# Earlier starts across engines: input transposes, weight prefetch for the output projection, finer waits for the branch and gate phases, and a reordered turn of the post-mix rows

A Trainium2 kernel in raw Bass, reviewed for correctness before it was run.

## The reference

~~~python
import math
import jax, jax.numpy as jnp
from jax import lax
import numpy as np
D_MODEL = 2048
BATCH = 1
SEQ = 256
DEPTH = 1
HEAD_DIM = 64
N_HEADS = D_MODEL // 256
ATTN_WIDTH = N_HEADS * 2 * HEAD_DIM
POOL_WINDOWS = (2, 4, 8, 16)
N_POOL_GROUPS = len(POOL_WINDOWS)
POOL_WIDTH = D_MODEL // 2
POOL_GROUP_DIM = POOL_WIDTH // N_POOL_GROUPS
N_BRANCH = 2
IN_COLS = 3 * ATTN_WIDTH + POOL_WIDTH + N_BRANCH * D_MODEL
D_FF = (11 * D_MODEL // 4) // 128 * 128
CONV_WIDTH = 3
Q_BLOCK = 128
NORM_EPS = 1e-6
SUBLN_EPS = 1e-5
kernel_name = 'hybrid_diffattn_pool_convffn_block'
def rms_norm(x, g, eps=NORM_EPS):
    xf = x.astype(jnp.float32)
    y = xf * lax.rsqrt(jnp.mean(xf * xf, axis=-1, keepdims=True) + eps)
    return (y * g.astype(jnp.float32)).astype(x.dtype)
def alibi_slopes():
    return jnp.asarray(np.array([2.0 ** (-8.0 * (h + 1) / N_HEADS) for h in range(N_HEADS)], dtype=np.float32))
def diff_attention(q, k, v, lam, slopes):
    B, S = q.shape[0], q.shape[1]
    nb = S // Q_BLOCK
    q_blocks = q.reshape(B, nb, Q_BLOCK, N_HEADS, 2, HEAD_DIM).transpose(1, 0, 2, 3, 4, 5)
    starts = jnp.arange(nb, dtype=jnp.int32) * Q_BLOCK
    key_pos = jnp.arange(S, dtype=jnp.int32)
    scale = HEAD_DIM ** -0.5
    def one_block(args):
        qb, start = args
        s = jnp.einsum('bqhcd,bkhcd->bhcqk', qb, k).astype(jnp.float32) * scale
        q_pos = start + jnp.arange(Q_BLOCK, dtype=jnp.int32)
        dist = jnp.abs(q_pos[:, None] - key_pos[None, :]).astype(jnp.float32)
        s = s - slopes[None, :, None, None, None] * dist[None, None, None]
        p = jax.nn.softmax(s, axis=-1)
        a = p[:, :, 0] - lam * p[:, :, 1]
        return jnp.einsum('bhqk,bkhe->bqhe', a.astype(v.dtype), v)
    out = lax.map(one_block, (q_blocks, starts))
    return out.transpose(1, 0, 2, 3, 4).reshape(B, S, N_HEADS, 2 * HEAD_DIM)
def pool_mixer(p, pool_w, pool_scale):
    B, S, _ = p.shape
    pg = p.reshape(B, S, N_POOL_GROUPS, POOL_GROUP_DIM)
    pf = pg.astype(jnp.float32)
    csum = jnp.pad(jnp.cumsum(pf, axis=1), ((0, 0), (1, 0), (0, 0), (0, 0)))
    t = jnp.arange(S, dtype=jnp.int32)
    halves = jnp.asarray(np.array([w // 2 for w in POOL_WINDOWS], dtype=np.int32))
    lo = jnp.clip(t[None, :] - halves[:, None], 0, S)
    hi = jnp.clip(t[None, :] + halves[:, None], 0, S)
    cnt = (hi - lo).astype(jnp.float32)
    c_g = csum.transpose(2, 0, 1, 3)
    take = jax.vmap(lambda cg, idx: cg[:, idx])
    win_sum = take(c_g, hi) - take(c_g, lo)
    mean = win_sum / cnt[:, None, :, None]
    mixed = (mean.transpose(1, 2, 0, 3) - pf).astype(p.dtype)
    y = jnp.einsum('bsgc,gcd->bsgd', mixed, pool_w)
    y = y * pool_scale.reshape(N_POOL_GROUPS, POOL_GROUP_DIM)
    return y.reshape(B, S, POOL_WIDTH)
def depthwise_conv_centred(u, w, b):
    up = jnp.pad(u, ((0, 0), (1, 1), (0, 0)))
    return up[:, :-2] * w[0] + up[:, 1:-1] * w[1] + up[:, 2:] * w[2] + b
def setup_inputs(seed: int = 0) -> dict:
    key = jax.random.key(seed)
    ks = jax.random.split(key, 24)
    f = jnp.float32
    L = DEPTH
    def nrm(k, shape, s):
        return jax.random.normal(k, shape, f) * s
    return {
        'x': nrm(ks[0], (BATCH, SEQ, D_MODEL), 1.0),
        'g_pre_mix': 1.0 + nrm(ks[1], (L, D_MODEL), 0.02),
        'w_in': nrm(ks[2], (L, D_MODEL, IN_COLS), D_MODEL ** -0.5),
        'b_gate': nrm(ks[3], (L, N_BRANCH * D_MODEL), 0.02),
        'lambda_q1': nrm(ks[4], (L, HEAD_DIM), 0.1),
        'lambda_k1': nrm(ks[5], (L, HEAD_DIM), 0.1),
        'lambda_q2': nrm(ks[6], (L, HEAD_DIM), 0.1),
        'lambda_k2': nrm(ks[7], (L, HEAD_DIM), 0.1),
        'subln_gain': 1.0 + nrm(ks[8], (L, 2 * HEAD_DIM), 0.02),
        'w_attn_branch': nrm(ks[9], (L, ATTN_WIDTH, D_MODEL), ATTN_WIDTH ** -0.5),
        'pool_w': nrm(ks[10], (L, N_POOL_GROUPS, POOL_GROUP_DIM, POOL_GROUP_DIM), POOL_GROUP_DIM ** -0.5),
        'pool_scale': 1.0 + nrm(ks[11], (L, POOL_WIDTH), 0.02),
        'w_pool_branch': nrm(ks[12], (L, POOL_WIDTH, D_MODEL), POOL_WIDTH ** -0.5),
        'w_out': nrm(ks[13], (L, D_MODEL, D_MODEL), D_MODEL ** -0.5),
        'g_post_mix': 1.0 + nrm(ks[14], (L, D_MODEL), 0.02),
        'g_pre_ffn': 1.0 + nrm(ks[15], (L, D_MODEL), 0.02),
        'w_up': nrm(ks[16], (L, D_MODEL, 2 * D_FF), D_MODEL ** -0.5),
        'conv_w': nrm(ks[17], (L, CONV_WIDTH, 2 * D_FF), CONV_WIDTH ** -0.5),
        'conv_b': nrm(ks[18], (L, 2 * D_FF), 0.02),
        'w_down': nrm(ks[19], (L, D_FF, D_MODEL), D_FF ** -0.5),
        'g_post_ffn': 1.0 + nrm(ks[20], (L, D_MODEL), 0.02),
    }
def reference(x, g_pre_mix, w_in, b_gate, lambda_q1, lambda_k1, lambda_q2, lambda_k2, subln_gain,
              w_attn_branch, pool_w, pool_scale, w_pool_branch, w_out, g_post_mix,
              g_pre_ffn, w_up, conv_w, conv_b, w_down, g_post_ffn):
    B, S, D = x.shape
    slopes = alibi_slopes()
    splits = [ATTN_WIDTH, 2 * ATTN_WIDTH, 3 * ATTN_WIDTH, 3 * ATTN_WIDTH + POOL_WIDTH]
    for l in range(DEPTH):
        lambda_init = 0.8 - 0.6 * math.exp(-0.3 * l)
        h = rms_norm(x, g_pre_mix[l])
        z = h @ w_in[l]
        q, k, v, pz, gz = jnp.split(z, splits, axis=-1)
        q = q.reshape(B, S, N_HEADS, 2, HEAD_DIM)
        k = k.reshape(B, S, N_HEADS, 2, HEAD_DIM)
        v = v.reshape(B, S, N_HEADS, 2 * HEAD_DIM)
        lam = (jnp.exp(jnp.sum(lambda_q1[l].astype(jnp.float32) * lambda_k1[l].astype(jnp.float32)))
               - jnp.exp(jnp.sum(lambda_q2[l].astype(jnp.float32) * lambda_k2[l].astype(jnp.float32)))
               + lambda_init)
        o = diff_attention(q, k, v, lam, slopes)
        o = rms_norm(o, subln_gain[l], SUBLN_EPS) * (1.0 - lambda_init)
        y_attn = o.reshape(B, S, ATTN_WIDTH) @ w_attn_branch[l]
        y_pool = pool_mixer(pz, pool_w[l], pool_scale[l]) @ w_pool_branch[l]
        gates = jax.nn.sigmoid(gz + b_gate[l]).reshape(B, S, N_BRANCH, D)
        merged = gates[:, :, 0] * y_attn + gates[:, :, 1] * y_pool
        x = x + rms_norm(merged @ w_out[l], g_post_mix[l])
        h2 = rms_norm(x, g_pre_ffn[l])
        u = depthwise_conv_centred(h2 @ w_up[l], conv_w[l], conv_b[l])
        gate, val = jnp.split(u, 2, axis=-1)
        y = (jax.nn.gelu(gate) * val) @ w_down[l]
        x = x + rms_norm(y, g_post_ffn[l])
    return x
_drawn_inputs = setup_inputs
def setup_inputs(seed=0):
    import zlib
    import numpy as np
    out = dict(_drawn_inputs(seed))
    spreads = {}
    factors = {'b_gate': 8.0,
     'lambda_k1': 3.094,
     'lambda_q2': 3.257,
     'subln_gain': 4.823,
     'pool_scale': 4.654,
     'g_post_mix': 3.388,
     'g_pre_ffn': 3.308,
     'conv_b': 3.469,
     'g_post_ffn': 4.961}
    for name, (base, spread) in spreads.items():
        noise = np.random.default_rng([zlib.crc32(name.encode()), seed]).standard_normal(out[name].shape)
        drawn = base * np.exp(spread * noise) if base else spread * noise
        out[name] = __import__('jax').numpy.asarray(drawn.astype(out[name].dtype))
    for name, factor in factors.items():
        out[name] = (out[name] * factor).astype(out[name].dtype)
    return out
~~~

## The kernel before

This version passed the check below.

Parts that the change does not touch are left out, as marked.

~~~python
from contextlib import ExitStack
import math
import numpy as np
import concourse.bass as bass
from concourse import mybir
F32 = mybir.dt.float32
F32R = mybir.dt.float32r
ACT = mybir.ActivationFunctionType
ALU = mybir.AluOpType
AX = mybir.AxisListType
P = 128
D = 2048
S = 256
TT = S // P
KC = D // P
HEADS = 8
HD = 64
AW = HEADS * 2 * HD
AC = AW // P
PW = D // 2
PC = PW // P
WINDOWS = (2, 4, 8, 16)
PAD = max(WINDOWS) // 2
PROW = S + 2 * PAD
DFF = (11 * D // 4) // P * P
FC = DFF // P
EPS = 1e-6
SUBLN_EPS = 1e-5
SCALE = HD ** -0.5
LAMBDA_INIT = 0.8 - 0.6 * math.exp(0.0)
PIECE = 2048
SLOTS = 4
GK = PIECE // S
WB = 512
Q_P = 4
Q_V = Q_P + 2
Q_GATE = Q_V + 2
Q_BRANCH = Q_GATE + 8
Q_OUT = Q_BRANCH + 4
Q_UP = Q_OUT + KC // SLOTS
Q_DOWN = Q_UP + FC // 2
Q_END = Q_DOWN + FC // SLOTS
COL = {}
# ... lines 44 to 48 left out
NPAR = _at
C_ID, C_DIST, C_SLOPE = 0, P, P + TT * S
NCONST = C_SLOPE + HEADS
SEMAPHORES = (
# ... lines 53 to 68 left out
def build(nc, x, w_in, w_attn_branch, pool_w, w_pool_branch, w_out, w_up, w_down,
          g_post_mix, g_pre_ffn, g_post_ffn, lambdas, params, consts, invcnt, out):
    with ExitStack() as ctx:
# ... lines 72 to 90 left out
        R = sb("R", [P, 1, S])
# ... lines 92 to 99 left out
        U = place[0]
# ... lines 101 to 125 left out
        G = sb("G", [P, 2, S])
# ... lines 127 to 132 left out
        ps = ctx.enter_context(nc.psum_tensor("ps", [P, 8, WB], F32))
        sem = {n: ctx.enter_context(nc.semaphore(n)) for n in SEMAPHORES}
# ... lines 135 to 166 left out
        def _(sp):
            def columns(w, h, col):
                return w.rearrange("(h k p) n -> h p k n", p=P, k=GK)[h, :, :, bass.ds(col, S)]
            def load(slot, q, src, first=False):
# ... lines 171 to 173 left out
                sp.dma_start(w_raw[slot][:, :].rearrange("p (k n) -> p k n", n=n) if len(src.shape) == 3
                             else w_raw[slot][:, :], src).then_inc(w_loaded[slot], 16)
            x_v = x.rearrange("(u p) d -> p u d", p=P)
            def load_x(i):
                sp.dma_start(xs[:, :, WB * i:WB * (i + 1)], x_v[:, :, WB * i:WB * (i + 1)]).then_inc(sem[f"x_loaded{i}"], 16)
            load_x(0)
            first_half = w_raw[0][:, :].rearrange("p (a k n) -> p a k n", a=2, n=S)
# ... lines 181 to 188 left out
            load(3, 0, columns(w_in, 1, S), first=True)
            def in_quads(first, last, col0):
                with sp.Fori(first, last) as q:
                    c0 = sp.snap((q - first) * (2 * S) + col0)
# ... lines 193 to 197 left out
            sp.wait_ge(sem["x_squared"], TT)
            sp.wait_ge(sem["xT_lo"], KC)
            sp.dma_start(icnt[:, :, :, :].rearrange("p g o s -> p (g o s)"), invcnt).then_inc(sem["invcnt_loaded"], 16)
            sp.dma_start(pw[:, :, :, :].rearrange("p g k n -> p (g k) n"),
                         pool_w.rearrange("g (k p) n -> p (g k) n", p=P)).then_inc(sem["poolw_loaded"], 16)
            for q in range(Q_V, Q_GATE):
                for slot in range(SLOTS):
                    col = 2 * AW + WB * (q - Q_V)
                    load(slot, q, w_in.rearrange("(h k p) n -> h p k n", p=P, k=4)[slot, :, :, col:col + WB])
            in_quads(Q_GATE, Q_BRANCH, 3 * AW + PW)
            with sp.Fori(Q_BRANCH, Q_OUT) as q:
                c0 = sp.snap((q - Q_BRANCH) * (2 * S))
                c1 = sp.snap((q - Q_BRANCH) * (2 * S) + S)
                for slot in range(SLOTS):
                    load(slot, q, columns(w_pool_branch if slot % 2 else w_attn_branch, 0, c0 if slot < 2 else c1))
            def row_quads(w, first, last):
                with sp.Fori(first, last) as q:
                    rows = [sp.snap((q - first) * (SLOTS * P) + P * s) for s in range(SLOTS)]
                    for slot in range(SLOTS):
                        load(slot, q, w[bass.ds(rows[slot], P), :])
            for slot in range(SLOTS):
                load(slot, Q_OUT, w_out[P * slot:P * slot + P, :])
            sp.wait_ge(sem["merged_ready"], 8)
            sp.wait_ge(w_used[3], Q_OUT)
            sp.dma_start(xrow[:, :, :], x_v).then_inc(sem["xrow_loaded"], 16)
            sp.dma_start(grow[:, :], g_post_mix.to_broadcast([P, D])).then_inc(sem["grow_loaded"], 16)
            sp.dma_start(g2row[:, :], g_pre_ffn.to_broadcast([P, D])).then_inc(sem["g2row_loaded"], 16)
            with sp.Fori(Q_OUT + 1, Q_UP) as q:
                rows = [sp.snap((q - Q_OUT) * (SLOTS * P) + P * s) for s in range(SLOTS)]
                for slot in range(SLOTS):
                    load(slot, q, w_out[bass.ds(rows[slot], P), :])
            with sp.Fori(Q_UP, Q_DOWN) as q:
                c0 = sp.snap((q - Q_UP) * S)
                c1 = sp.snap((q - Q_UP) * S + DFF)
                for slot in range(SLOTS):
                    load(slot, q, columns(w_up, slot % 2, c0 if slot < 2 else c1))
            sp.wait_ge(sem["y_scaled"], 2 * SLOTS)
            sp.dma_start(grow[:, :], g_post_ffn.to_broadcast([P, D])).then_inc(sem["grow2_loaded"], 16)
            row_quads(w_down, Q_DOWN, Q_END)
            out_v = out.rearrange("(u p) d -> u p d", p=P)
            for u in range(TT):
                for b in range(4):
                    if b < 3:
                        sp.wait_ge(sem["out_ready"], 3 * u + b + 1)
                    else:
                        sp.wait_ge(sem["out_pool"], u + 1)
                    sp.dma_start(out_v[u, :, WB * b:WB * (b + 1)], xrow[:, u, WB * b:WB * (b + 1)]).then_inc(sem["out_stored"], 16)
            sp.wait_ge(sem["out_stored"], 16 * 4 * TT)
        @block.gpsimd
        def _(pool):
# ... lines 248 to 294 left out
            def gain_x1(u, b, name, count):
                pool.wait_ge(sem[name], count)
                cols = slice(WB * b, WB * (b + 1))
                nc.gpsimd.tensor_tensor(ybuf[:, u, cols], xrow[:, u, cols], g2row[:, cols], ALU.mult).then_inc(sem[f"x1g_ready{u}"], 1)
            power("y_var", 1, 4, 1, "y_rstd")
            pool.wait_ge(sem["g2row_loaded"], 16)
            for b in range(2):
                gain_x1(0, b, "x1_ready", b + 1)
# ... lines 303 to 309 left out
            for u in range(TT):
# ... lines 311 to 313 left out
                nc.gpsimd.tensor_tensor(xrow[:, u, WB * b:WB * (b + 1)], ybuf[:, u, WB * b:WB * (b + 1)],
                                        xrow[:, u, WB * b:WB * (b + 1)], ALU.add).then_inc(sem["out_pool"], 1)
        @block.scalar
        def _(act):
            def split_hi(slot, q, q1, d1):
                act.wait_ge(w_loaded[slot], d1)
                if not (isinstance(q, int) and q == 0):
                    act.wait_ge(w_used[slot], q)
                nc.scalar.activation(w_hi[slot][:, :], w_raw[slot][:, :], ACT.Copy).then_inc(w_hi_ready[slot], 1)
            def copy_half(g, slot, q1):
                act.wait_ge(w_used[slot], q1)
                nc.scalar.activation(tmp[g % 2][:, :, :], pair(g, 1), ACT.Copy).then_inc(half_copied[g], 1)
            act.dma_start(cst[:, :], consts).then_inc(sem["const_loaded"], 16)
            act.dma_start(par[:, :], params).then_inc(sem["par_loaded"], 16)
            act.dma_start(lamv[:, :, :, :].rearrange("p a b d -> p (a b d)"), lambdas.to_broadcast([P, 4 * HD])).then_inc(sem["lam_loaded"], 16)
            def turn_hi(c):
                act.wait_ge(sem["xT_turned"], c // 4 + 1)
                src = ps[:, turn_bank(c), (c % 2) * S:(c % 2 + 1) * S]
                nc.scalar.activation(xT[:, 0, c, :], src, ACT.Copy, scale=column("g_pre_mix", c)).then_inc(sem["xT_hi"], 1)
            act.wait_ge(sem["par_loaded"], 16)
            H = PIECE // 2
            for c in range(4):
                turn_hi(c)
            act.wait_ge(sem["first_loaded"], 16)
            nc.scalar.activation(w_hi[0][:, 0:H], w_raw[0][:, 0:H], ACT.Copy).then_inc(sem["first_w_hi"], 1)
            for c in range(4, 8):
                turn_hi(c)
            act.wait_ge(w_loaded[0], 16)
            nc.scalar.activation(w_hi[0][:, H:], w_raw[0][:, H:], ACT.Copy).then_inc(w_hi_ready[0], 1)
            for c in range(8, KC):
                turn_hi(c)
            def square_x(u):
                if u:
                    act.wait_ge(sem["x_squared"], u)
                nc.scalar.activation(junk[:, :], xs[:, u, :], ACT.Square, accum_out=ss[:, u:u + 1]).then_inc(sem["x_squared"], 1)
            square_x(0)
            split_hi(1, 0, 1, 16)
            square_x(1)
            split_hi(2, 0, 1, 16)
            nc.scalar.mul(hbias[:, :], par[:, COL["b_gate"][0]:COL["b_gate"][0] + 2 * KC], 0.5).then_inc(sem["bias_halved"], 1)
            nc.scalar.mul(gain[:, :], column("subln_gain"), 1.0 - LAMBDA_INIT).then_inc(sem["gain_scaled"], 1)
            act.wait_ge(sem["lam_sum"], 1)
            nc.scalar.activation(lexp, lsum, ACT.Exp).then_inc(sem["lam_exp"], 1)
            def copy_R(n):
                act.wait_ge(sem["R_summed"], n)
                nc.scalar.copy(R[:, 0, :], ps[:, 7, 0:S]).then_inc(sem["R_ready"], 1)
            def splits(q, slots):
                for slot in slots:
                    split_hi(slot, q, q + 1, 16 * (q + 1))
            for q in range(Q_V):
# ... lines 364 to 370 left out
            for q in range(Q_V, Q_GATE):
                splits(q, [3])
                splits(q + 1, [0, 1])
                if q == Q_GATE - 1:
                    for n in range(PC):
                        act.wait_ge(sem["pooled"], n // 2 + 1)
                        ins = nc.scalar.activation(pooled[:, n, :], ps[:, 4 + n // 2, (n % 2) * S:(n % 2 + 1) * S],
                                                   ACT.Copy, scale=column("pool_scale", n))
                        if n % 4 == 3:
                            ins.then_inc(bank_free[2 + n // 4], 1)
                splits(q + 1, [2])
                act.wait_ge(w_used[3], q + 1)
                for u in range(TT):
                    nc.scalar.activation(v[:, u, WB * (q - Q_V):WB * (q - Q_V + 1)], ps[:, 2 * (q - Q_V) + u, :],
                                         ACT.Copy, scale=rstd[:, u:u + 1]).then_inc(sem["v_ready"], 1)
            act.wait_ge(sem["bias_halved"], 1)
            act.wait_ge(sem["gain_scaled"], 1)
            with act.Fori(Q_GATE, Q_BRANCH) as q:
                q1, q2, d1, d2 = act.snap(q + 1), act.snap(q + 2), act.snap(q * 16 + 16), act.snap(q * 16 + 32)
# ... lines 390 to 392 left out
                for u in range(TT):
                    act.wait_ge(sem["neg_max"], hu if u == 0 else hu2)
                    for c in range(2):
                        ins = nc.scalar.activation(t[u][:, c, :], t[u][:, c, :], ACT.Exp, bias=nmax[:, u, c:c + 1],
# ... lines 397 to 414 left out
                act.wait_ge(sem["o_rstd"], h1)
                for u in range(TT):
                    ins = nc.scalar.activation(o[:, u, :], ps[:, 7, u * P:(u + 1) * P], ACT.Copy, scale=rstd[:, 2 + u:3 + u])
                ins.then_inc(sem["o_scaled"], 1)
                split_hi(2, q1, q2, d2)
                act.wait_ge(sem["oT_turned"], h1)
                nc.scalar.activation(oT[:, 0, bass.ds(h, 1), :], ps[:, 6:7, 0:S], ACT.Copy, scale=gain[:, 0:1]).then_inc(sem["oT_hi"], 1)
                copy_half(1, 3, q1)
                tanh(1)
            nc.scalar.activation(yp[:, 0, :, :], pooled[:, :, :], ACT.Copy).then_inc(sem["yp_hi"], 1)
            def branch_quad(q, before_last=None):
                q1, q2, d1, d2 = quad_values(act, q)
                n, m = value(act, q - 1), value(act, q - Q_BRANCH + 1)
                split_hi(3, q, q1, d1)
                act.wait_ge(bank_free[2], m)
                copy_half(0, 0, q1)
                split_hi(0, q1, q2, d2)
                act.wait_ge(bank_free[3], m)
                copy_half(1, 1, q1)
# ... lines 434 to 443 left out
            def first_chunks(src, scale):
                for slot in range(3):
                    chunk_hi(slot, src[:, slot:slot + 1, :], scale).then_inc(sem["first_hi"], 1)
            def row_phase(src, scale, first, last, ready):
                act.wait_ge(*ready)
                with act.Fori(first, last - 1) as q:
                    q1, q2, d1, d2 = act.snap(q + 1), act.snap(q + 2), act.snap(q * 16 + 16), act.snap(q * 16 + 32)
                    k = [act.snap((q - first) * SLOTS + 3 + s) for s in range(SLOTS)]
                    for i, slot in enumerate((3, 0, 1, 2)):
                        act.wait_ge(w_used[slot], q if slot == 3 else q1)
                        chunk_hi(slot, src[:, bass.ds(k[i], 1), :], scale)
                        if slot == 3:
                            split_hi(3, q, q1, d1)
                        else:
                            split_hi(slot, q1, q2, d2)
                act.wait_ge(w_used[3], last - 1)
                chunk_hi(3, src[:, SLOTS * (last - first) - 1:SLOTS * (last - first), :], scale)
                splits(last - 1, [3])
# ... lines 462 to 529 left out
        def _(dve):
            def split_lo(slot, q1):
                dve.wait_ge(w_hi_ready[slot], q1)
                nc.vector.tensor_tensor(w_lo[slot][:, :], w_raw[slot][:, :], w_hi[slot][:, :].bitcast(F32),
                                        ALU.subtract).then_inc(w_lo_ready[slot], 1)
            def sum_halves(g, n):
                dve.wait_ge(half_copied[g], n)
# ... lines 537 to 543 left out
            def turn_lo(c):
                dve.wait_ge(sem["xT_hi"], c - c % 2 + 2)
                src = ps[:, turn_bank(c), (c % 2) * S:(c % 2 + 1) * S]
                nc.vector.scalar_tensor_tensor(xT[:, 1, c, :], src, column("g_pre_mix", c), xT[:, 0, c, :].bitcast(F32),
                                               ALU.mult, ALU.subtract).then_inc(sem["xT_lo"], 1)
            H = PIECE // 2
            for c in range(4):
                turn_lo(c)
            dve.wait_ge(sem["first_w_hi"], 1)
            nc.vector.tensor_tensor(w_lo[0][:, 0:H], w_raw[0][:, 0:H], w_hi[0][:, 0:H].bitcast(F32), ALU.subtract).then_inc(sem["first_w_lo"], 1)
            for c in range(4, 8):
                turn_lo(c)
            dve.wait_ge(w_hi_ready[0], 1)
            nc.vector.tensor_tensor(w_lo[0][:, H:], w_raw[0][:, H:], w_hi[0][:, H:].bitcast(F32), ALU.subtract).then_inc(w_lo_ready[0], 1)
            for c in range(8, KC):
                turn_lo(c)
            split_lo(1, 1)
            def variance(squared, n, col, width, size, eps, done):
                dve.wait_ge(sem[squared], n)
                nc.vector.tensor_scalar(var[:, col:col + width], ss[:, col:col + width], 1.0 / size, eps,
                                        ALU.mult, ALU.add).then_inc(sem[done], 1)
            def diagonal(rstd_ready):
                dve.wait_ge(sem[rstd_ready], 1)
                for u in range(TT):
                    ins = nc.vector.tensor_scalar(diag[:, u * P:(u + 1) * P], ident, rstd[:, u:u + 1], None, ALU.mult)
                ins.then_inc(sem["diag_ready"], 1)
            variance("x_squared", TT, 0, 2, D, EPS, "x_var")
            split_lo(2, 1)
            dve.wait_ge(sem["ones_set"], 3)
            diagonal("x_rstd")
            dve.wait_ge(sem["lam_loaded"], 16)
            nc.vector.tensor_tensor(lamp[:, :, :], lamv[:, :, 0, :], lamv[:, :, 1, :], ALU.mult).then_inc(sem["lam_prod"], 1)
            dve.wait_ge(sem["lam_prod"], 1)
            nc.vector.tensor_reduce(lsum, lamp[:, :, :], AX.X, ALU.add).then_inc(sem["lam_sum"], 1)
            for q in range(Q_V):
                split_lo(3, q + 1)
                split_lo(0, q + 2)
# ... lines 581 to 593 left out
                if q == 0:
                    dve.wait_ge(sem["lam_exp"], 1)
                    nc.vector.scalar_tensor_tensor(lam, lexp[:, 0:1], LAMBDA_INIT, lexp[:, 1:2], ALU.add, ALU.subtract).then_inc(sem["lam_ready"], 1)
            for q in range(Q_V, Q_GATE):
                split_lo(3, q + 1)
# ... lines 599 to 601 left out
            with dve.Fori(Q_GATE, Q_BRANCH) as q:
# ... lines 603 to 613 left out
                for u in range(TT):
# ... lines 615 to 621 left out
                    nc.vector.scalar_tensor_tensor(probs[:, u, :], t[u][:, 0, :], einv[:, u, 0:1], t[u][:, 1, :],
                                                   ALU.mult, ALU.subtract).then_inc(sem["probs_ready"], 1)
                split_lo(3, q1)
                split_lo(0, q2)
# ... lines 626 to 629 left out
                split_lo(1, q2)
                dve.wait_ge(sem["o_squared"], h1)
                nc.vector.tensor_scalar(var[:, 2:4], ss[:, 2:4], 1.0 / P, SUBLN_EPS, ALU.mult, ALU.add).then_inc(sem["o_var"], 1)
                split_lo(2, q2)
                dve.wait_ge(sem["oT_hi"], h1)
                nc.vector.scalar_tensor_tensor(oT[:, 1, bass.ds(h, 1), :], ps[:, 6:7, 0:S], gain[:, 0:1],
                                               oT[:, 0, bass.ds(h, 1), :].bitcast(F32), ALU.mult, ALU.subtract).then_inc(sem["oT_lo"], 1)
                sum_halves(1, n)
                scale_tokens(1, n, zt(1)).then_inc(z_scaled[1], 1)
            dve.wait_ge(sem["yp_hi"], 1)
            nc.vector.tensor_tensor(yp[:, 1, :, :], pooled[:, :, :], yp[:, 0, :, :].bitcast(F32), ALU.subtract).then_inc(sem["yp_lo"], 1)
            dve.wait_ge(sem["gate_ready"], 16)
            def branch_quad(q, before_last=None):
                q1, q2 = value(dve, q + 1), value(dve, q + 2)
                n, m = value(dve, q - 1), value(dve, q - Q_BRANCH + 1)
                m1 = value(dve, q - Q_BRANCH + 2)
                a1 = [value(dve, (q - Q_BRANCH) * 2 + (1 + s)) for s in range(2)]
                def gate(g, count, tile, done):
                    dve.wait_ge(bank_free[g], count)
                    nc.vector.scalar_tensor_tensor(zt(g % 2), gates[:, bass.ds(tile, 2), :], 1.0, zt(g % 2),
                                                   ALU.add, ALU.mult).then_inc(sem[f"gated{g % 2}"], 1)
                    dve.wait_ge(sem[f"gated{g % 2}"], done)
                for s in range(2):
# ... lines 653 to 661 left out
                    gate(2 * s + 1, n if s == 0 else m1, tile2, a1[s])
                    nc.vector.tensor_tensor(merged[:, bass.ds(tile, 2), :], zt(0), zt(1), ALU.add).then_inc(sem["merged_ready"], 1)
                    dve.wait_ge(sem["merged_ready"], a1[s])
            def chunk_lo(slot, src, scale):
                return nc.vector.scalar_tensor_tensor(chunk[:, slot:slot + 1, 1, :], src, scale, chunk[:, slot:slot + 1, 0, :].bitcast(F32),
                                                      ALU.mult, ALU.subtract)
            def first_chunks(src, scale, done):
                for slot in range(3):
                    dve.wait_ge(sem["first_hi"], done + slot + 1)
                    chunk_lo(slot, src[:, slot:slot + 1, :], scale).then_inc(sem["first_lo"], 1)
            def row_phase(src, scale, first, last):
                with dve.Fori(first, last - 1) as q:
                    q1, q2 = dve.snap(q + 1), dve.snap(q + 2)
                    k = [dve.snap((q - first) * SLOTS + 3 + s) for s in range(SLOTS)]
                    for i, slot in enumerate((3, 0, 1, 2)):
                        dve.wait_ge(w_hi_ready[slot], q1 if slot == 3 else q2)
                        chunk_lo(slot, src[:, bass.ds(k[i], 1), :], scale)
                        split_lo(slot, q1 if slot == 3 else q2)
# ... lines 680 to 686 left out
            def row_variance(u, col, name):
# ... lines 688 to 694 left out
                return rstd[:, r:r + 1]
            def scale_y(u, b, factor, name):
                nc.vector.scalar_tensor_tensor(ybuf[:, u, WB * b:WB * (b + 1)], ps[:, 4 * u + b, :], factor,
                                               grow[:, WB * b:WB * (b + 1)], ALU.mult, ALU.mult).then_inc(sem[f"{name}_scaled"], 1)
            def add_x(u, b, name, count, done):
                dve.wait_ge(sem[f"{name}_scaled"], count)
                nc.vector.tensor_tensor(xrow[:, u, WB * b:WB * (b + 1)], ybuf[:, u, WB * b:WB * (b + 1)],
                                        xrow[:, u, WB * b:WB * (b + 1)], ALU.add).then_inc(sem[done], 1)
            def x1T_lo(u, b):
                dve.wait_ge(sem["x1T_hi"], 4 * u + b + 1)
                nc.vector.tensor_tensor(xT[:, 1, 4 * b:4 * b + 4, u * P:(u + 1) * P], ps[:, 4 * u + b, :].rearrange("p (k s) -> p k s", k=4),
                                        xT[:, 0, 4 * b:4 * b + 4, u * P:(u + 1) * P].bitcast(F32), ALU.subtract).then_inc(sem["x1T_lo"], 1)
            dve.wait_ge(sem["xrow_loaded"], 16)
            dve.wait_ge(sem["grow_loaded"], 16)
            factor = row_variance(0, 4, "y")
            for b in range(4):
# ... lines 711 to 717 left out
            scale_y(1, 0, factor, "y")
            add_x(1, 0, "y", 5, "x1_ready")
            dve.wait_ge(sem["x1_ready"], 3)
            dve.wait_ge(sem["g2row_loaded"], 16)
            nc.vector.tensor_tensor(ybuf[:, 1, 0:WB], xrow[:, 1, 0:WB], g2row[:, 0:WB], ALU.mult).then_inc(sem["x1g_first"], 1)
            scale_y(1, 1, factor, "y")
            add_x(1, 1, "y", 6, "x1_ready")
            for b in range(1, 4):
                x1T_lo(0, b)
                if b == 1:
                    x1T_lo(1, 0)
                if b > 1:
                    scale_y(1, b, factor, "y")
                    add_x(1, b, "y", 5 + b, "x1_ready")
            for b in range(1, 4):
                x1T_lo(1, b)
            split_lo(2, Q_UP + 1)
            variance("x1_squared", TT, 0, 2, D, EPS, "x1_var")
            dve.wait_ge(sem["x1_rstd"], 1)
            for u in range(TT):
                ins = nc.vector.tensor_scalar(diag[:, u * P:(u + 1) * P], ident, rstd[:, u:u + 1], None, ALU.mult)
            ins.then_inc(sem["diag_ready"], 1)
            def up_quad(q, is_first=False, before_last=None):
                q1, q2, n, i1 = value(dve, q + 1), value(dve, q + 2), value(dve, q - 5), value(dve, q - Q_UP + 1)
                taps_done = [value(dve, (q - Q_UP) * 4 + (GATED0 + k)) for k in (1, 3, 4)]
# ... lines 743 to 768 left out
                tile = value(dve, (q - Q_UP) * 2)
                nc.vector.tensor_tensor(hidden[:, bass.ds(tile, 2), :], G[:, :, :], tmp[1][:, :, :], ALU.mult).then_inc(sem["act_ready"], 1)
            up_quad(Q_UP, is_first=True)
            with dve.Fori(Q_UP + 1, Q_DOWN - 1) as q:
# ... lines 773 to 784 left out
        def _(pe):
            def ready(slot, q1):
                pe.wait_ge(w_hi_ready[slot], q1)
                pe.wait_ge(w_lo_ready[slot], q1)
            def column_piece(slot, q1, g, moving, c0, last, first=True, half=None, chunk_wait=None):
                if half != 0:
                    ready(slot, q1)
                for k in range(GK) if half is None else range(4 * half, 4 * half + 4):
                    c = c0 + k
                    if chunk_wait:
                        chunk_wait(c)
                    for j in range(2):
                        col = slice(k * S + j * P, k * S + (j + 1) * P)
# ... lines 798 to 801 left out
                if half != 0:
                    ins.then_inc(w_used[slot], 1)
            def token_piece(slot, u, moving_of, stationary_of, bank_of, groups, first, last, before=None):
                for w, hl in ((w_hi, 0), (w_lo, 0), (w_hi, 1)):
                    for g in range(groups):
                        if before and w is w_hi and hl == 0:
                            before(g)
                        ins = nc.tensor.matmul(ps[:, bank_of(g), :], stationary_of(hl), moving_of(w, g),
                                               start=(first and w is w_hi and hl == 0), stop=(last and hl == 1),
                                               skip_group_check=True)
                return ins
            def turn_x(i):
                pe.wait_ge(sem[f"x_loaded{i}"], 16)
                for k in range(4):
                    for u in range(TT):
                        ins = nc.tensor.transpose(ps[:, turn_bank(4 * i + k), (k % 2) * S + u * P:(k % 2) * S + (u + 1) * P],
                                                  xs[:, u, (4 * i + k) * P:(4 * i + k + 1) * P], ident)
                ins.then_inc(sem["xT_turned"], 1)
            def spread_R():
                nc.tensor.matmul(ps[:, 7, 0:S], ones[:, :], diag, start=True, stop=True).then_inc(sem["R_summed"], 1)
            pe.wait_ge(sem["const_loaded"], 16)
            turn_x(0)
            pe.wait_ge(sem["first_w_lo"], 1)
            column_piece(0, 1, 0, xT, 0, False, half=0)
            turn_x(1)
            pe.wait_ge(sem["xT_lo"], 8)
            column_piece(0, 1, 0, xT, 0, False, half=1)
            turn_x(2)
            turn_x(3)
            pe.wait_ge(sem["xT_lo"], KC)
            column_piece(1, 1, 0, xT, GK, True, first=False)
            column_piece(2, 1, 1, xT, 0, False)
            pe.wait_ge(sem["diag_ready"], 1)
            spread_R()
            column_piece(3, 1, 1, xT, GK, True, first=False)
            with pe.Fori(1, Q_V) as q:
                q1 = pe.snap(q + 1)
                for g in range(2):
# ... lines 840 to 842 left out
            for q in range(Q_V, Q_GATE):
                pe.wait_ge(bank_free[q - Q_V], Q_V)
                for slot in range(SLOTS):
                    if q == Q_GATE - 1 and slot == 2:
                        pe.wait_ge(sem["poolw_loaded"], 16)
                        for grp in range(4):
                            pe.wait_ge(sem["mixed_ready"], grp + 1)
                            for j in range(2):
                                for k in range(2):
                                    ins = nc.tensor.matmul(ps[:, 4 + grp, j * S:(j + 1) * S], pw[:, grp, k, j * P:(j + 1) * P],
                                                           mixed[:, 2 * grp + k, :], start=(k == 0), stop=(k == 1), skip_group_check=True)
                            ins.then_inc(sem["pooled"], 1)
                    ready(slot, q + 1)
                    for k in range(4):
                        c = 4 * slot + k
                        for u in range(TT):
                            ins = token_piece(slot, u, lambda w, g: w[slot][:, WB * k:WB * (k + 1)],
                                              lambda hl: xT[:, hl, c, u * P:(u + 1) * P],
                                              lambda g: 2 * (q - Q_V) + u, 1, c == 0, c == KC - 1)
                    ins.then_inc(w_used[slot], 1)
            pe.wait_ge(sem["v_ready"], 4)
            pe.wait_ge(bank_free[2], 1)
            pe.wait_ge(bank_free[3], 1)
            with pe.Fori(Q_GATE, Q_BRANCH) as q:
                q1, nf, h1 = pe.snap(q + 1), pe.snap(q - 2), pe.snap(q - Q_GATE + 1)
                hu2 = pe.snap((q - Q_GATE) * 2 + 2)
                pe.wait_ge(sem["head_qk"], h1)
                for c in range(2):
                    rows = slice(c * HD, (c + 1) * HD)
                    for u in range(TT):
                        ins = nc.tensor.matmul(ps[:, 4 + c, u * S:(u + 1) * S], qk_head[rows, 0, u * P:(u + 1) * P],
                                               qk_head[rows, 1, :], start=True, stop=True, skip_group_check=True)
                ins.then_inc(sem["scores_done"], 1)
                pe.wait_ge(bank_free[0], nf)
                column_piece(0, q1, 0, xT, 0, False)
                column_piece(1, q1, 0, xT, GK, True, first=False)
                pe.wait_ge(sem["probs_ready"], hu2)
                for u in range(TT):
                    for k in range(TT):
                        ins = nc.tensor.transpose(ps[:, 6, k * S + u * P:k * S + (u + 1) * P], probs[:, u, k * P:(k + 1) * P], ident)
                ins.then_inc(sem["pT_turned"], 1)
                pe.wait_ge(bank_free[1], nf)
                column_piece(2, q1, 1, xT, 0, False)
                pe.wait_ge(sem["pT_ready"], h1)
                pe.wait_ge(sem["head_v"], h1)
                for u in range(TT):
                    for k in range(TT):
                        ins = nc.tensor.matmul(ps[:, 7, u * P:(u + 1) * P], pT[:, k, u * P:(u + 1) * P], v_head[:, k, :],
                                               start=(k == 0), stop=(k == TT - 1), skip_group_check=True)
                ins.then_inc(sem["o_done"], 1)
                column_piece(3, q1, 1, xT, GK, True, first=False)
                pe.wait_ge(sem["o_scaled"], h1)
                for u in range(TT):
                    ins = nc.tensor.transpose(ps[:, 6, u * P:(u + 1) * P], o[:, u, :], ident)
                ins.then_inc(sem["oT_turned"], 1)
            with pe.Fori(Q_BRANCH, Q_OUT) as q:
                q1, nf, mf = pe.snap(q + 1), pe.snap(q - 2), pe.snap(q - Q_BRANCH + 1)
                for g in range(4):
                    if g % 2:
                        pe.wait_ge(sem["yp_lo"], 1)
                    else:
                        pe.wait_ge(sem["oT_lo"], HEADS)
                    pe.wait_ge(bank_free[g], nf if g < 2 else mf)
                    column_piece(g, q1, g, yp if g % 2 else oT, 0, True)
            def row_piece(slot, u, first, last, before=None):
                return token_piece(slot, u, lambda w, g: w[slot][:, WB * g:WB * (g + 1)],
                                   lambda hl: chunk[:, slot, hl, u * P:(u + 1) * P],
                                   lambda g: 4 * u + g, 4, first, last, before)
            def row_phase(first, last, done, order, bank_wait, first_chunks, between=None):
                def quad(q1, is_first):
                    for slot in range(SLOTS):
                        ready(slot, q1)
                        if is_first and slot < 3:
                            pe.wait_ge(sem["first_lo"], first_chunks + slot + 1)
                        for u in order:
                            ins = row_piece(slot, u, is_first and slot == 0, False,
                                            before=(lambda g: bank_wait(u, g)) if is_first and slot == 0 else None)
                        ins.then_inc(w_used[slot], 1)
                quad(first + 1, True)
                with pe.Fori(first + 1, last - 1) as q:
                    quad(pe.snap(q + 1), False)
                for u in range(TT):
                    for slot in range(SLOTS):
# ... lines 926 to 929 left out
                        if slot < 3:
                            ins = row_piece(slot, u, False, False)
                            if u == 1:
                                ins.then_inc(w_used[slot], 1)
                        else:
                            for g in range(4):
# ... lines 936 to 939 left out
                                if u == 1 and g == 3:
                                    ins.then_inc(w_used[slot], 1)
                                else:
                                    ins.then_inc(done, 1)
            def turn_x1(u, b):
                if (u, b) == (1, 0):
                    pe.wait_ge(sem["x1g_first"], 1)
# ... lines 947 to 952 left out
            def after_branches(u, g):
                if g % 2 == 0:
                    grp = 2 * u + g // 2
                    pe.wait_ge(bank_free[grp], 18 if grp < 2 else 5)
            row_phase(Q_OUT, Q_UP, sem["y_done"], (0, 1), after_branches, 0,
                      between=lambda: [turn_x1(0, b) for b in range(2)])
            for b in range(2, 4):
                turn_x1(0, b)
            def turned(c):
                if c % 4 == 0:
                    turn_x1(1, c // 4)
                    pe.wait_ge(sem["x1T_lo"], 4 + c // 4 + 1)
            column_piece(0, Q_UP + 1, 0, xT, 0, False, chunk_wait=turned)
            column_piece(1, Q_UP + 1, 0, xT, GK, True, first=False, chunk_wait=turned)
            pe.wait_ge(sem["diag_ready"], 2)
            spread_R()
            column_piece(2, Q_UP + 1, 1, xT, 0, False)
            column_piece(3, Q_UP + 1, 1, xT, GK, True, first=False)
            with pe.Fori(Q_UP + 1, Q_DOWN) as q:
                q1, nf = pe.snap(q + 1), pe.snap(q - 6)
                for g in range(2):
# ... lines 974 to 976 left out
            def after_up(u, g):
                if u == 0 and g % 2 == 0:
                    pe.wait_ge(bank_free[g // 2], Q_DOWN - 6)
            row_phase(Q_DOWN, Q_END, sem["y2_done"], (1, 0), after_up, 3)
GATED0 = 8
def kernel(**inputs):
# ... lines 983 to 996 left out
    consts = np.concatenate([np.eye(P), dist.reshape(P, TT * S), np.tile(slopes, (P, 1))], axis=1).astype(np.float32)
# ... lines 998 to 1005 left out
    args = [nc.dram_tensor(f"in_{k}", a.shape, F32, kind="ExternalInput").ap() for k, a in arrays.items()]
    out = nc.dram_tensor("out", (S, D), F32, kind="ExternalOutput").ap()
# ... lines 1008 to 1011 left out
~~~

## The change

The change shortens stalls between phases. All four input transposes are issued before the first projection. `w_out` quads are prefetched ahead of the row loads. Single coarse waits (`v_ready`, `oT_lo`, `yp_lo`) become per-bank or per-chunk waits, so the tensor engine starts on the parts that are ready. Vector work on the second token tile is interleaved with the first so that each `xT` chunk is complete just before its matmuls, and small scalar work moves off the startup path.

~~~diff
--- before.py
+++ after.py
@@ -209,32 +209,30 @@
                 c0 = sp.snap((q - Q_BRANCH) * (2 * S))
                 c1 = sp.snap((q - Q_BRANCH) * (2 * S) + S)
                 for slot in range(SLOTS):
                     load(slot, q, columns(w_pool_branch if slot % 2 else w_attn_branch, 0, c0 if slot < 2 else c1))
-            def row_quads(w, first, last):
-                with sp.Fori(first, last) as q:
-                    rows = [sp.snap((q - first) * (SLOTS * P) + P * s) for s in range(SLOTS)]
-                    for slot in range(SLOTS):
-                        load(slot, q, w[bass.ds(rows[slot], P), :])
-            for slot in range(SLOTS):
-                load(slot, Q_OUT, w_out[P * slot:P * slot + P, :])
-            sp.wait_ge(sem["merged_ready"], 8)
-            sp.wait_ge(w_used[3], Q_OUT)
-            sp.dma_start(xrow[:, :, :], x_v).then_inc(sem["xrow_loaded"], 16)
-            sp.dma_start(grow[:, :], g_post_mix.to_broadcast([P, D])).then_inc(sem["grow_loaded"], 16)
-            sp.dma_start(g2row[:, :], g_pre_ffn.to_broadcast([P, D])).then_inc(sem["g2row_loaded"], 16)
-            with sp.Fori(Q_OUT + 1, Q_UP) as q:
-                rows = [sp.snap((q - Q_OUT) * (SLOTS * P) + P * s) for s in range(SLOTS)]
+            for q in range(Q_OUT, Q_UP):
+                if q == Q_OUT + 2:
+                    sp.wait_ge(sem["merged_ready"], 8)
+                    sp.wait_ge(w_used[3], Q_OUT)
+                    sp.dma_start(xrow[:, :, :], x_v).then_inc(sem["xrow_loaded"], 16)
+                if q == Q_OUT + 3:
+                    sp.dma_start(grow[:, :], g_post_mix.to_broadcast([P, D])).then_inc(sem["grow_loaded"], 16)
+                    sp.dma_start(g2row[:, :], g_pre_ffn.to_broadcast([P, D])).then_inc(sem["g2row_loaded"], 16)
                 for slot in range(SLOTS):
-                    load(slot, q, w_out[bass.ds(rows[slot], P), :])
+                    row = P * ((q - Q_OUT) * SLOTS + slot)
+                    load(slot, q, w_out[row:row + P, :])
             with sp.Fori(Q_UP, Q_DOWN) as q:
                 c0 = sp.snap((q - Q_UP) * S)
                 c1 = sp.snap((q - Q_UP) * S + DFF)
                 for slot in range(SLOTS):
                     load(slot, q, columns(w_up, slot % 2, c0 if slot < 2 else c1))
             sp.wait_ge(sem["y_scaled"], 2 * SLOTS)
             sp.dma_start(grow[:, :], g_post_ffn.to_broadcast([P, D])).then_inc(sem["grow2_loaded"], 16)
-            row_quads(w_down, Q_DOWN, Q_END)
+            with sp.Fori(Q_DOWN, Q_END) as q:
+                rows = [sp.snap((q - Q_DOWN) * (SLOTS * P) + P * s) for s in range(SLOTS)]
+                for slot in range(SLOTS):
+                    load(slot, q, w_down[bass.ds(rows[slot], P), :])
             out_v = out.rearrange("(u p) d -> u p d", p=P)
             for u in range(TT):
                 for b in range(4):
                     if b < 3:
@@ -330,8 +328,10 @@
                 act.wait_ge(sem["xT_turned"], c // 4 + 1)
                 src = ps[:, turn_bank(c), (c % 2) * S:(c % 2 + 1) * S]
                 nc.scalar.activation(xT[:, 0, c, :], src, ACT.Copy, scale=column("g_pre_mix", c)).then_inc(sem["xT_hi"], 1)
             act.wait_ge(sem["par_loaded"], 16)
+            nc.scalar.mul(hbias[:, :], par[:, COL["b_gate"][0]:COL["b_gate"][0] + 2 * KC], 0.5).then_inc(sem["bias_halved"], 1)
+            nc.scalar.mul(gain[:, :], column("subln_gain"), 1.0 - LAMBDA_INIT).then_inc(sem["gain_scaled"], 1)
             H = PIECE // 2
             for c in range(4):
                 turn_hi(c)
             act.wait_ge(sem["first_loaded"], 16)
@@ -345,14 +345,12 @@
             def square_x(u):
                 if u:
                     act.wait_ge(sem["x_squared"], u)
                 nc.scalar.activation(junk[:, :], xs[:, u, :], ACT.Square, accum_out=ss[:, u:u + 1]).then_inc(sem["x_squared"], 1)
+            split_hi(1, 0, 1, 16)
             square_x(0)
-            split_hi(1, 0, 1, 16)
+            split_hi(2, 0, 1, 16)
             square_x(1)
-            split_hi(2, 0, 1, 16)
-            nc.scalar.mul(hbias[:, :], par[:, COL["b_gate"][0]:COL["b_gate"][0] + 2 * KC], 0.5).then_inc(sem["bias_halved"], 1)
-            nc.scalar.mul(gain[:, :], column("subln_gain"), 1.0 - LAMBDA_INIT).then_inc(sem["gain_scaled"], 1)
             act.wait_ge(sem["lam_sum"], 1)
             nc.scalar.activation(lexp, lsum, ACT.Exp).then_inc(sem["lam_exp"], 1)
             def copy_R(n):
                 act.wait_ge(sem["R_summed"], n)
@@ -420,9 +418,10 @@
                 act.wait_ge(sem["oT_turned"], h1)
                 nc.scalar.activation(oT[:, 0, bass.ds(h, 1), :], ps[:, 6:7, 0:S], ACT.Copy, scale=gain[:, 0:1]).then_inc(sem["oT_hi"], 1)
                 copy_half(1, 3, q1)
                 tanh(1)
-            nc.scalar.activation(yp[:, 0, :, :], pooled[:, :, :], ACT.Copy).then_inc(sem["yp_hi"], 1)
+            for c in (slice(0, PC // 2), slice(PC // 2, PC)):
+                nc.scalar.activation(yp[:, 0, c, :], pooled[:, c, :], ACT.Copy).then_inc(sem["yp_hi"], 1)
             def branch_quad(q, before_last=None):
                 q1, q2, d1, d2 = quad_values(act, q)
                 n, m = value(act, q - 1), value(act, q - Q_BRANCH + 1)
                 split_hi(3, q, q1, d1)
@@ -566,10 +565,10 @@
                 dve.wait_ge(sem[rstd_ready], 1)
                 for u in range(TT):
                     ins = nc.vector.tensor_scalar(diag[:, u * P:(u + 1) * P], ident, rstd[:, u:u + 1], None, ALU.mult)
                 ins.then_inc(sem["diag_ready"], 1)
+            split_lo(2, 1)
             variance("x_squared", TT, 0, 2, D, EPS, "x_var")
-            split_lo(2, 1)
             dve.wait_ge(sem["ones_set"], 3)
             diagonal("x_rstd")
             dve.wait_ge(sem["lam_loaded"], 16)
             nc.vector.tensor_tensor(lamp[:, :, :], lamv[:, :, 0, :], lamv[:, :, 1, :], ALU.mult).then_inc(sem["lam_prod"], 1)
@@ -635,10 +634,11 @@
                 nc.vector.scalar_tensor_tensor(oT[:, 1, bass.ds(h, 1), :], ps[:, 6:7, 0:S], gain[:, 0:1],
                                                oT[:, 0, bass.ds(h, 1), :].bitcast(F32), ALU.mult, ALU.subtract).then_inc(sem["oT_lo"], 1)
                 sum_halves(1, n)
                 scale_tokens(1, n, zt(1)).then_inc(z_scaled[1], 1)
-            dve.wait_ge(sem["yp_hi"], 1)
-            nc.vector.tensor_tensor(yp[:, 1, :, :], pooled[:, :, :], yp[:, 0, :, :].bitcast(F32), ALU.subtract).then_inc(sem["yp_lo"], 1)
+            for i, c in enumerate((slice(0, PC // 2), slice(PC // 2, PC))):
+                dve.wait_ge(sem["yp_hi"], i + 1)
+                nc.vector.tensor_tensor(yp[:, 1, c, :], pooled[:, c, :], yp[:, 0, c, :].bitcast(F32), ALU.subtract).then_inc(sem["yp_lo"], 1)
             dve.wait_ge(sem["gate_ready"], 16)
             def branch_quad(q, before_last=None):
                 q1, q2 = value(dve, q + 1), value(dve, q + 2)
                 n, m = value(dve, q - 1), value(dve, q - Q_BRANCH + 1)
@@ -723,15 +723,13 @@
             scale_y(1, 1, factor, "y")
             add_x(1, 1, "y", 6, "x1_ready")
             for b in range(1, 4):
                 x1T_lo(0, b)
-                if b == 1:
-                    x1T_lo(1, 0)
-                if b > 1:
-                    scale_y(1, b, factor, "y")
-                    add_x(1, b, "y", 5 + b, "x1_ready")
-            for b in range(1, 4):
-                x1T_lo(1, b)
+                x1T_lo(1, b - 1)
+                if b < 3:
+                    scale_y(1, b + 1, factor, "y")
+                    add_x(1, b + 1, "y", 6 + b, "x1_ready")
+            x1T_lo(1, 3)
             split_lo(2, Q_UP + 1)
             variance("x1_squared", TT, 0, 2, D, EPS, "x1_var")
             dve.wait_ge(sem["x1_rstd"], 1)
             for u in range(TT):
@@ -811,24 +809,24 @@
                                                skip_group_check=True)
                 return ins
             def turn_x(i):
                 pe.wait_ge(sem[f"x_loaded{i}"], 16)
+                if i == 3:
+                    pe.wait_ge(sem["xT_lo"], 4)
                 for k in range(4):
                     for u in range(TT):
                         ins = nc.tensor.transpose(ps[:, turn_bank(4 * i + k), (k % 2) * S + u * P:(k % 2) * S + (u + 1) * P],
                                                   xs[:, u, (4 * i + k) * P:(4 * i + k + 1) * P], ident)
                 ins.then_inc(sem["xT_turned"], 1)
             def spread_R():
                 nc.tensor.matmul(ps[:, 7, 0:S], ones[:, :], diag, start=True, stop=True).then_inc(sem["R_summed"], 1)
             pe.wait_ge(sem["const_loaded"], 16)
-            turn_x(0)
+            for i in range(4):
+                turn_x(i)
             pe.wait_ge(sem["first_w_lo"], 1)
             column_piece(0, 1, 0, xT, 0, False, half=0)
-            turn_x(1)
             pe.wait_ge(sem["xT_lo"], 8)
             column_piece(0, 1, 0, xT, 0, False, half=1)
-            turn_x(2)
-            turn_x(3)
             pe.wait_ge(sem["xT_lo"], KC)
             column_piece(1, 1, 0, xT, GK, True, first=False)
             column_piece(2, 1, 1, xT, 0, False)
             pe.wait_ge(sem["diag_ready"], 1)
@@ -859,9 +857,8 @@
                             ins = token_piece(slot, u, lambda w, g: w[slot][:, WB * k:WB * (k + 1)],
                                               lambda hl: xT[:, hl, c, u * P:(u + 1) * P],
                                               lambda g: 2 * (q - Q_V) + u, 1, c == 0, c == KC - 1)
                     ins.then_inc(w_used[slot], 1)
-            pe.wait_ge(sem["v_ready"], 4)
             pe.wait_ge(bank_free[2], 1)
             pe.wait_ge(bank_free[3], 1)
             with pe.Fori(Q_GATE, Q_BRANCH) as q:
                 q1, nf, h1 = pe.snap(q + 1), pe.snap(q - 2), pe.snap(q - Q_GATE + 1)
@@ -872,16 +869,18 @@
                     for u in range(TT):
                         ins = nc.tensor.matmul(ps[:, 4 + c, u * S:(u + 1) * S], qk_head[rows, 0, u * P:(u + 1) * P],
                                                qk_head[rows, 1, :], start=True, stop=True, skip_group_check=True)
                 ins.then_inc(sem["scores_done"], 1)
+                pe.wait_ge(sem["v_ready"], 2)
                 pe.wait_ge(bank_free[0], nf)
                 column_piece(0, q1, 0, xT, 0, False)
                 column_piece(1, q1, 0, xT, GK, True, first=False)
                 pe.wait_ge(sem["probs_ready"], hu2)
                 for u in range(TT):
                     for k in range(TT):
                         ins = nc.tensor.transpose(ps[:, 6, k * S + u * P:k * S + (u + 1) * P], probs[:, u, k * P:(k + 1) * P], ident)
                 ins.then_inc(sem["pT_turned"], 1)
+                pe.wait_ge(sem["v_ready"], 4)
                 pe.wait_ge(bank_free[1], nf)
                 column_piece(2, q1, 1, xT, 0, False)
                 pe.wait_ge(sem["pT_ready"], h1)
                 pe.wait_ge(sem["head_v"], h1)
@@ -894,17 +893,19 @@
                 pe.wait_ge(sem["o_scaled"], h1)
                 for u in range(TT):
                     ins = nc.tensor.transpose(ps[:, 6, u * P:(u + 1) * P], o[:, u, :], ident)
                 ins.then_inc(sem["oT_turned"], 1)
+            def head_ready(c):
+                if c in (0, HEADS - 1):
+                    pe.wait_ge(sem["oT_lo"], HEADS - (c == 0))
+            def pooled_ready(c):
+                if c in (0, PC // 2):
+                    pe.wait_ge(sem["yp_lo"], 1 + c // (PC // 2))
             with pe.Fori(Q_BRANCH, Q_OUT) as q:
                 q1, nf, mf = pe.snap(q + 1), pe.snap(q - 2), pe.snap(q - Q_BRANCH + 1)
                 for g in range(4):
-                    if g % 2:
-                        pe.wait_ge(sem["yp_lo"], 1)
-                    else:
-                        pe.wait_ge(sem["oT_lo"], HEADS)
                     pe.wait_ge(bank_free[g], nf if g < 2 else mf)
-                    column_piece(g, q1, g, yp if g % 2 else oT, 0, True)
+                    column_piece(g, q1, g, yp if g % 2 else oT, 0, True, chunk_wait=pooled_ready if g % 2 else head_ready)
             def row_piece(slot, u, first, last, before=None):
                 return token_piece(slot, u, lambda w, g: w[slot][:, WB * g:WB * (g + 1)],
                                    lambda hl: chunk[:, slot, hl, u * P:(u + 1) * P],
                                    lambda g: 4 * u + g, 4, first, last, before)
@@ -958,11 +959,14 @@
                       between=lambda: [turn_x1(0, b) for b in range(2)])
             for b in range(2, 4):
                 turn_x1(0, b)
             def turned(c):
-                if c % 4 == 0:
-                    turn_x1(1, c // 4)
-                    pe.wait_ge(sem["x1T_lo"], 4 + c // 4 + 1)
+                b, first = divmod(c, 4)
+                if first == 0:
+                    if b < 3:
+                        turn_x1(1, b + 1)
+                    pe.wait_ge(sem["x1T_lo"], (3, 5, 7, 8)[b])
+            turn_x1(1, 0)
             column_piece(0, Q_UP + 1, 0, xT, 0, False, chunk_wait=turned)
             column_piece(1, Q_UP + 1, 0, xT, GK, True, first=False, chunk_wait=turned)
             pe.wait_ge(sem["diag_ready"], 2)
             spread_R()
~~~

## The check

The check is the build for the chip, then a run in the instruction-level simulator with its race detector on. The run must end, and the outputs must be finite and agree with the reference within bounds. The ways it can end:

A. it passes
B. a data race: two accesses to the same memory (SBUF, PSUM or DRAM) that nothing orders, a PSUM bank conflict among them
C. a semaphore race: a wait that different increments can meet, or an increment or clear that is not ordered with a wait and can change what the wait sees
D. deadlock or hang: instructions wait on each other for ever, whether the build finds the cycle, the simulator stops, or the run times out
E. NaN or inf turns up in an output or on the way
F. wrong values: finite, but they differ from the reference by more than the check allows
G. a read of memory that was never written or still holds another tile's data, or an access out of bounds
H. the build refuses the kernel: no space, an operand or instruction that the hardware rules do not allow, or a check of the builder such as low-precision accumulation
I. the chip stops the program with an error

## The review, before the run

**Input transposes (least trust).** `turn_x(0..3)` now run before any projection, and the only new guard is `if i == 3: pe.wait_ge(sem["xT_lo"], 4)`. `turn_bank` is not shown.
- The old code ran `column_piece(0, ..., half=0)` in group 0 (banks 0 and 1) among the turns, so those banks are very likely not used for turning.
- With two chunks per bank and six banks (2 to 7), chunks 0-11 fill six fresh banks and chunks 12-15 reuse the banks of chunks 0-3.
- `xT_lo >= 4` implies `xT_hi >= 4`, so both readers have left those banks.
- If only four banks rotated, `turn_x(2)` would race. The guard's form argues for six.
- There is no cycle: `turn_lo(3)` needs only `turn_x(0)` and ACT.

**x1 turn.** `x1T_lo(0,0)` must lie in omitted lines, since the old final wait was 8.
- The new DVE order is (0,0), (0,1), (1,0), (0,2), (1,1), (0,3), (1,2), (1,3).
- Chunks 0-3 need b=0 of both tiles, complete at count 3. The next groups are complete at 5, 7 and 8, matching `(3, 5, 7, 8)[b]`.
- `column_piece(0)` writes banks 0 and 1 at count 3, after (0,0) and (0,1) were read. Banks 2 and 3 are written only after count 8.
- `add_x(1, b + 1, "y", 6 + b, ...)` gives 7 and 8, as before.

**Deadlock in that block.** `x1T_lo(1,1)` now precedes `add_x(1,3)` and needs `turn_x1(1,1)`.
- PE issues that turn at c=0, before its wait for 3, and it needs only `add_x(1,1)` and Pool.
- `turn_x1(1,2)` needs `add_x(1,2)`, which follows (1,0). `turn_x1(1,3)` needs `add_x(1,3)`, which follows (1,1). The chain closes.
- Unseen ACT code could break it only by squaring row 1 of x1 before its (1,1) copy, which is unlikely.
- The turn order on PE is unchanged, so `x1T_hi >= 4u+b+1` keeps its meaning.

**V evacuation.** V quad 6 uses banks 0 and 1, and quad 7 uses banks 2 and 3. ACT posts two `v_ready` for each quad. The waits for 2 before group 0 and 4 before group 1 match. Scores use banks 4 and 5, still guarded by `bank_free[2] >= 1`.

**Branch inputs.**
- `head_ready` waits for 7 at chunk 0 and 8 at chunk 7, and `oT_lo` rises once per head, so chunks 0-6 are covered.
- The wait for 8 still comes before groups 2 and 3, so bank 6 is not overwritten under DVE's last read.
- For group 0, `bank_free[0] >= 14` equals 6 projection trips plus 8 gate trips.
- `yp_hi` and `yp_lo` each reach 2. Chunks 0 and 4 wait for 1 and 2, matching the halves.

**SP loads.** Q_OUT=20 and Q_UP=24.
- The wait for `merged_ready` 8 and `w_used[3]` 20 still precedes `xrow`, `grow` and `g2row`. Neither count needs quad 22.
- Quad 21 loads earlier under `load`'s own slot wait.
- Row offsets match the old expression. `row_quads` has no other visible caller, and its `w_down` loop is inlined unchanged.

**Startup on ACT and DVE.**
- `hbias` and `gain` need only `par_loaded`, which is already waited for.
- `split_lo(2, 1)` moves ahead of the `x_squared` wait, but its producer `split_hi(2)` precedes `square_x(1)`, so there is no cycle.
- `junk` would matter if it shared bytes with `w_lo[2]`. Other visible writers still follow `x_squared`: SP's `icnt` and `pw` loads and DVE's later work.

**Operands and numerics.** The `yp` slices keep the same ranks and `bitcast(F32)`. The arithmetic and accumulation order are unchanged. Each new wait is on a semaphore that, in the visible code, a single engine raises in order.

What remains is hidden aliasing, `turn_bank` and the ACT order.

A 81%, B 8%, C 1%, D 5%, E 1%, F 2%, G 1%, H 1%, I 0%.

Forecast: A

## The result

The version passed the check.

## Which parts matter

Each of these was run through the same check:

- the change without its part at lines 213 to 236 (from `def row_quads(w, first, last):`) of the kernel before: passed the check
- the change without its part at lines 334 to 424 (from `H = PIECE // 2`) of the kernel before: deadlocked ("DeadlockException: Deadlock detected! / simulate(): machine quiescent with 40 timeline(s) still parked — deadlock: /   core 0 I-1532: parked on SemWait { wait: SyncWait { sync_type: semaphore, id: 189, ant_name: Some("yp_hi"), wait_mode: sem_ge_imm, wait_value: Some(2), wait_reg: None }, receive_overhead_ns: 7 }")
- the change without its part at lines 898 to 964 (from `with pe.Fori(Q_BRANCH, Q_OUT) as q:`) of the kernel before: failed with a data race ("RaceCondition: Single-core race (core 0) / READ(yp_100) without proper synchronization with prior op WRITE(yp_100) which is Activation instruction #239, but this READ is only synchronized with Activation instructions through #238. / Prior Instruction I-829 : ACT Activation out=[dt.float32r@yp_100_set+1024:[[4096, 128], [1, 1024]]] in=[dt.float32@pooled_90_set+1024:[[2048, 128], [1, 1024]], 0, 1, 0] func=ActivationFunctionType.Copy  update:S[yp_hi]++1")

## Why

Two runs decide the `yp` split. The rest stands on the full pass, on the passing run without the SP part and on counts in the printed code.

**The `yp` halves.** PC/2 = 4 chunks of 256 columns make 1024 elements per half.
- ACT writes the halves and raises `yp_hi` twice. DVE waits with `dve.wait_ge(sem["yp_hi"], i + 1)` and raises `yp_lo` twice. PE waits for 1 at chunk 0 and 2 at chunk 4.
- With the old PE part, one `pe.wait_ge(sem["yp_lo"], 1)` covers all eight chunks. The detector reported READ(yp_100) against Activation #239, which writes `yp_100_set+1024`, 1024 elements per partition: the second hi half. The read was "only synchronized with Activation instructions through #238". Count 1 now proves only the first half.
- With the old ACT part, ACT raises `yp_hi` once, after its gate loop, and goes on to its branch quads. In DVE's code the first half is subtracted after count 1, then comes the wait for 2. No printed line raises `yp_hi` again, so DVE waits for an increment that ACT never makes. The tool names `yp_hi` and `wait_value: Some(2)`. The tie to DVE comes from the code.

**`oT` in the branch phase.** `head_ready` waits for 7 at chunk 0 and 8 at chunk 7, and `oT_lo` rises once per head. Group 0 finishes only after count 8, so DVE's last read of bank 6 precedes groups 2 and 3. Waiting for 7 alone would leave chunk 7 unordered (not run).

**The x1 turn.** DVE's order is now (0,0), (0,1), (1,0), (0,2), (1,1), (0,3), (1,2), (1,3). Here (0,0) is taken from omitted lines, as the old final count of 8 requires.
- Chunk groups of four are complete at 3, 5, 7 and 8, as `(3, 5, 7, 8)[b]` says. At 3, banks 0 and 1 have been read, so group 0 may overwrite them.
- The waits and the order must change together. The old `turned` waits for 5 at chunk 0, before PE issues `turn_x1(1,1)` at chunk 4. In the new DVE order the fifth increment is (1,1), which needs that turn, so the count would stop at 4. That deadlock was not run alone: the run with the old PE part also had the old `turned`, but reported the `yp` race.
- `column_piece` calls `ready(slot, q1)` before the chunk waits, so the turns issued inside it also need that slot's splits. That held before the change too.

**V banks.** Quad 6 uses banks 0 and 1, and quad 7 uses banks 2 and 3, with two `v_ready` each. The waits for 2 and 4 stand before groups 0 and 1, and `bank_free[2]` and `bank_free[3]` still guard banks 4 to 7. Waiting for 2 before both groups would leave banks 2 and 3 without a wait of their own; they would rest on ACT making the V copies before the exps that PE's wait for `probs_ready` depends on (not run).

**Input transposes.** Only turn 3 has a new wait, `pe.wait_ge(sem["xT_lo"], 4)`. That fits a rotation in which its four chunks reuse the banks of chunks 0-3. Since `turn_lo` follows `xT_hi`, both readers are done. `turn_bank` is left out, so the bank map is inferred. Dropping this wait was not run.

**SP order.** The waits for `merged_ready` 8 and `w_used[3]` 20 still precede `xrow`, and the row offsets are unchanged. The check also passes without this part, so the rest does not depend on it.

**Not settled.** The V waits, the turn guard and the DVE reorder were not left out one by one. The gain in time is not shown.

## On a chip

A simulator pass does not show that the earlier starts save time on the chip; no timing is shown. The Trainium skill's page "PSUM — Partial Sum Buffer" says two engines in one bank and quadrant at once raise an error, and the early bank writes here are kept apart only by the semaphores that were checked. The same page says the accumulate bits carry over between kernels, and the start flags inside `column_piece` are in omitted lines.

## The review in hindsight

The forecast was right. The deciding steps were the counts: writing out DVE's new x1 order and matching it to `(3, 5, 7, 8)[b]`, and following `yp_hi` and `yp_lo` to 2 on all three engines. The left-out runs bear out the `yp` half: remove either the producer's or the consumer's share and the check fails.

The `turn_bank` step rested on the guard's form rather than on the map, and the review said so. The pass is consistent with it.

One link was passed over. `column_piece` runs `ready(slot, q1)` before it calls `chunk_wait`, so `turn_x1(1,1)` also needs the slot 0 splits and `turn_x1(1,3)` the slot 1 splits. The review said of the `turn_x1(1,1)` turn that it "needs only `add_x(1,1)` and Pool", which is incomplete. The pass shows that it did no harm here, and both turns already sat behind the same `ready` calls before the change.

## What to carry to other kernels

When one producer step is split in two, recount its semaphore on every engine it passes through. The runs here show both failures: a consumer left at the old count reads the second half unordered, and a producer left with one increment starves a wait for two. When a producer's order changes, list which piece each count now stands for and compare every threshold with that list.
